# A change to a kernel

A Trainium2 kernel in Tile for eight cores. Each change is traced through the code before it is run; then its result is given, and at the end why.

## The inputs

From the reference program:

~~~python
D_MODEL = 1024
BATCH = 1
SEQ = 512
DEPTH = 2
D_MIX = D_MODEL
SB_HEAD_DIM = 64
SB_HEADS = (D_MIX // 2) // SB_HEAD_DIM
SB_WIDTH = SB_HEADS * SB_HEAD_DIM
SB_BLOCK = 128
GLA_HEADS = 4
GLA_DV = (D_MIX // 2) // GLA_HEADS
GLA_DK = GLA_DV // 2
GLA_K_WIDTH = GLA_HEADS * GLA_DK
GLA_V_WIDTH = GLA_HEADS * GLA_DV
GLA_RANK = 16
GLA_GATE_NORM = 16.0
GLA_CHUNK = 64
D_IN_PROJ = 3 * SB_WIDTH + 2 * GLA_K_WIDTH + 2 * GLA_V_WIDTH + GLA_RANK
N_GROUPS = 4
EXPERTS_PER_GROUP = 8
TOP_K_IN_GROUP = 2
D_EXPERT = 256
N_MOD = 6
EPS = 1e-6
kernel_name = "hybrid_sb_gla_hmoe_adaln"
_drawn_inputs = setup_float32
def setup_float32(seed: int = 0) -> dict:
    key = jax.random.key(0)
    ks = jax.random.split(key, 20)
    f32 = jnp.float32
    nrm = lambda k, shape, s: jax.random.normal(k, shape, f32) * s
    L, D = DEPTH, D_MODEL
    return {
        "x": nrm(ks[0], (BATCH, SEQ, D), 1.0),
        "c": nrm(ks[1], (BATCH, D), 1.0),
        "w_ada": nrm(ks[2], (L, D, N_MOD * D), 0.5 * D ** -0.5),
        "b_ada": nrm(ks[3], (L, N_MOD * D), 0.02),
        "norm_mix": 1.0 + nrm(ks[4], (L, D), 0.02),
        "norm_ffn": 1.0 + nrm(ks[5], (L, D), 0.02),
        "w_in": nrm(ks[6], (L, D, D_IN_PROJ), D ** -0.5),
        "w_gk2": nrm(ks[7], (L, GLA_RANK, GLA_K_WIDTH), GLA_RANK ** -0.5),
        "b_gk": 2.0 + nrm(ks[8], (L, GLA_K_WIDTH), 0.1),
        "q_gain": 1.0 + nrm(ks[9], (L, SB_HEAD_DIM), 0.02),
        "k_gain": 1.0 + nrm(ks[10], (L, SB_HEAD_DIM), 0.02),
        "gla_gain": 1.0 + nrm(ks[11], (L, GLA_DV), 0.02),
        "w_out": nrm(ks[12], (L, D_MIX, D), D_MIX ** -0.5),
        "w_router_grp": nrm(ks[13], (L, D, N_GROUPS), D ** -0.5),
        "b_router_grp": nrm(ks[14], (L, N_GROUPS), 0.01),
        "w_router_exp": nrm(ks[15], (L, D, N_GROUPS * EXPERTS_PER_GROUP), D ** -0.5),
        "b_router_exp": nrm(ks[16], (L, N_GROUPS * EXPERTS_PER_GROUP), 0.01),
        "w_gate": nrm(ks[17], (L, N_GROUPS, EXPERTS_PER_GROUP, D, D_EXPERT), D ** -0.5),
        "w_up": nrm(ks[18], (L, N_GROUPS, EXPERTS_PER_GROUP, D, D_EXPERT), D ** -0.5),
        "w_down": nrm(ks[19], (L, N_GROUPS, EXPERTS_PER_GROUP, D_EXPERT, D), D_EXPERT ** -0.5),
    }
def setup_float32(seed=0):
    import zlib
    import numpy as np
    out = dict(_drawn_inputs(seed))
    spreads = {}
    factors = {'norm_mix': 4.057,
     'norm_ffn': 3.149,
     'b_gk': 3.142,
     'q_gain': 8.0,
     'k_gain': 7.466,
     'gla_gain': 7.547,
     'b_router_grp': 5.635,
     'b_router_exp': 4.292}
    for name, (base, spread) in spreads.items():
        noise = np.random.default_rng([zlib.crc32(name.encode()), seed]).standard_normal(out[name].shape)
        drawn = base * np.exp(spread * noise) if base else spread * noise
        out[name] = __import__('jax').numpy.asarray(drawn.astype(out[name].dtype))
    for name, factor in factors.items():
        out[name] = (out[name] * factor).astype(out[name].dtype)
    return out
def setup_inputs():
    return {k: jnp.asarray(v).astype(jnp.bfloat16) for k, v in setup_float32(0).items()}
~~~

## The kernel

This version passes the check below. Parts that the changes do not touch are left out, as marked.

~~~python
import numpy as np
from concourse import mybir, bass
from concourse.kernels.custom_comms.mesh import (
    tile_mesh_allgather_device,
    tile_mesh_alltoall_device,
)
F32 = mybir.dt.float32
F16 = mybir.dt.float16
BF = mybir.dt.bfloat16
I32 = mybir.dt.int32
ACT = mybir.ActivationFunctionType
OP = mybir.AluOpType
AX = mybir.AxisListType
GROUPS = [list(range(8))]
ALL = ("core_a", "core_b", "hbm")
EPS = 1e-6
BIG = 1024.0
CAP = 64
def input_shard_spec():
    return {
        "c": (None, ALL),
        "w_ada": (None, ALL, None),
        "w_out": (None, None, ALL),
        "w_gate": (None, ("core_a", "core_b"), "hbm", None, None),
        "w_up": (None, ("core_a", "core_b"), "hbm", None, None),
        "w_down": (None, ("core_a", "core_b"), "hbm", None, None),
    }
# ... lines 28 to 51 left out
def kernel(tc, ins, outs):
    nc = tc.nc
    ve, te, gp, sy = nc.vector, nc.tensor, nc.gpsimd, nc.sync
# ... lines 55 to 60 left out
    ):
        def ps(dt=F32):
            n = 512 if dt == F32 else 1024
            return pp.tile([128, n], dt, name="ps", tag="ps")
        def after(later, earlier, sync=True):
            cls = mybir.DependencyClass.Sync if sync else mybir.DependencyClass.NoSync
            tc.add_manual_dep(
                later.ins, earlier.ins.name, mybir.DependencyInfo(cls, mybir.DependencyReason.DATA), reason="gate"
            )
        sc = nc.scalar
        act_set = sc.preload_act_table_set
        def warm(n, dep=None):
            p = ps()
            for i in range(n):
                m = te.matmul(p[:], wz[:, 0:128], wz[:], start=True, stop=True)
                if i == 0 and dep is not None:
                    after(m, dep)
        class Exchange:
            def __init__(self, outs_):
                self.cm = tc.collective(replica_groups=GROUPS, shared_outs=outs_, sems=len(outs_))
                self.cc = self.cm.__enter__()
                self.n = 0
            def send(self, o, i, kw):
                cc, n = self.cc, self.n
                self.n += 1
                inc = cc.remote_dma_broadcast_einops(o, i, remote_sem=cc.sems[n], **kw)
                cc.wait_inc(cc.sems[n], inc, acquire=[o])
            def close(self):
                self.cm.__exit__(None, None, None)
        AG = dict(repeat="R p f -> S p R f")
        A2A = dict(rearrange="R p S f -> S p R f")
        pid = sy.partition_id()
        pv = ve.partition_id()
        act_set("natural_log_exp_and_others")
        wz = pool.tile([128, 512], F16, name="wz")
        ve.memset(wz[:], 0.0)
        cb = pool.tile([128, 1], BF, name="cb")
        sy.dma_start(out=cb[:], in_=ins["c"][0].rearrange("(p o) -> p o", o=1))
        wa = [pool.tile([128, 6144], BF, name=f"wa{l}", tag=f"tW{l}") for l in range(2)]
        sy.dma_start(out=wa[0][:, 0:2048], in_=ins["w_ada"][0][:, 0:2048])
        tab = pool.tile([128, tab_np.shape[1]], F16, name="tab")
        sy.dma_start(out=tab[:, 0:128], in_=table[:, 0:128])
        T = {k: tab[:, o : o + n] for k, (o, n) in off.items()}
        xb = pool.tile([128, 4, 1024], BF, name="xb", tag="tC")
# ... lines 105 to 107 left out
        vecs = pool.tile([128, 128], BF, name="vecs")
# ... lines 109 to 120 left out
        gqk = [pool.tile([128, 2, 64], BF, name=f"gqk{l}") for l in range(2)]
        small = [pool.tile([128, 68], BF, name=f"small{l}") for l in range(2)]
        wrf = [pool.tile([128, 8, 36], BF, name=f"wrf{l}") for l in range(2)]
        brr = [pool.tile([1, 36], BF, name=f"brr{l}") for l in range(2)]
        def load_win(l):
            wi[l] = pool.tile([128, 8, 528], BF, name=f"wi{l}", tag="wi")
            w = ins["w_in"][l].rearrange("(k p) f -> p k f", p=128)
            hh = pid // 2
            half = pid % 2
            cols = [
                (0, pid * 64, 64),
                (64, 512 + pid * 64, 64),
                (128, 1024 + pid * 64, 64),
                (192, 2560 + pid * 64, 64),
                (256, 1536 + hh * 64, 64),
                (320, 1792 + hh * 64, 64),
                (384, 2048 + hh * 128 + half * 64, 64),
                (448, 2048 + hh * 128 + (1 - half) * 64, 64),
                (512, 3072, 16),
            ]
            for k0 in (0, 4):
                for o, s, n in cols:
                    kk = slice(k0, k0 + 4)
                    src = w[:, kk, s : s + n] if isinstance(s, int) else w[:, kk, bass.ds(s, n)]
                    sy.dma_start(out=wi[l][:, kk, o : o + n], in_=src)
        def load_small(l):
            s = small[l]
            hh = pid // 2
            gp.memset(s[0:64, 0:64], 0.0)
            sy.dma_start(out=s[0:16, 0:64], in_=ins["w_gk2"][l][:, bass.ds(hh * 64, 64)])
            sy.dma_start(out=s[16:17, 0:64], in_=ins["b_gk"][l : l + 1, bass.ds(hh * 64, 64)])
            sy.dma_start(out=gqk[l][:, 0], in_=ins["q_gain"][l : l + 1, :].to_broadcast([128, 64]))
            sy.dma_start(out=gqk[l][:, 1], in_=ins["k_gain"][l : l + 1, :].to_broadcast([128, 64]))
            sy.dma_start(out=s[32:48, 0:64], in_=ins["w_gk2"][l][:, bass.ds(hh * 64, 64)])
            sy.dma_start(
                out=s[64:128, 66:67],
                in_=ins["gla_gain"][l].rearrange("(p o) -> p o", o=1)[bass.ds((pid % 2) * 64, 64), :],
            )
        def load_router(l):
            g = ins["w_router_grp"][l].rearrange("(k p) f -> p k f", p=128)
            e = ins["w_router_exp"][l].rearrange("(k p) f -> p k f", p=128)
            sy.dma_start(out=wrf[l][:, :, 0:4], in_=g)
            sy.dma_start(out=wrf[l][:, :, 4:36], in_=e)
            sy.dma_start(out=brr[l][:, 0:4], in_=ins["b_router_grp"][l : l + 1, :])
            sy.dma_start(out=brr[l][:, 4:36], in_=ins["b_router_exp"][l : l + 1, :])
        def load_wout(l):
            wo[l] = pool.tile([128, 8, 128], BF, name=f"wo{l}", tag="wo")
            for h in range(2):
                sy.dma_start(
                    out=wo[l][h * 64 : h * 64 + 64],
                    in_=ins["w_out"][l][h * 512 : h * 512 + 512, :].rearrange("(r p) c -> p r c", p=64),
                )
        def load_exp(l, gate=None):
            wgu[l] = pool.tile([128, 4, 8, 512], BF, name=f"wgu{l}", tag="wgu")
            wd[l] = pool.tile([128, 4, 2, 1024], BF, name=f"wd{l}", tag="wd")
# ... lines 176 to 189 left out
        idf = pool.tile([128, 128], F32, name="idf")
        gp.tensor_copy(idf[:], T["ident"])
        idb = pool.tile([128, 128], BF, name="idb")
        gp.tensor_copy(idb[:], T["ident"])
        tricf = pool.tile([128, 258], F32, name="tricf")
# ... lines 195 to 197 left out
        onesf = pool.tile([128, 128], F32, name="onesf")
        gp.memset(onesf[:], 1.0)
        ones16 = pool.tile([128, 128], F16, name="ones16")
        gp.memset(ones16[:], 1.0)
        def rsqrt(out, in_, n, tmp):
            ve.tensor_scalar(tmp, in_, 1.0 / n, EPS, op0=OP.mult, op1=OP.add)
            sc.activation(tmp, tmp, ACT.Ln)
            sc.activation(out, tmp, ACT.Exp, scale=-0.5)
        csg = pool.tile([128, 2], F32, name="csg")
        c2 = pool.tile([128, 2], F16, name="c2")
# ... lines 208 to 211 left out
        ve.tensor_copy(c2[:, 0:1], csg[:, 1:2])
        ve.tensor_tensor(c2[:, 1:2], csg[:, 1:2], c2[:, 0:1], op=OP.subtract)
        mods = pool.tile([128, 2, 48], F32, name="mods")
        vT = pool.tile([128, 128], F32, name="vT")
        vT2 = vT[:].rearrange("p (l j) -> p l j", l=2)
        def gemv(name, jobs, dsts):
            n = len(jobs)
            p = ps()
            for i, (l, j) in enumerate(jobs):
                te.matmul(
                    p[:, 2 * i : 2 * i + 2], wa[l][:, j * 128 : (j + 1) * 128], c2[:], start=True, stop=True
                )
            mp = pool.tile([128, n], F32, name=f"mp{name}")
            mg = pool.tile([128, 8, n], F32, name=f"mg{name}")
            def send():
                ve.tensor_reduce(
                    mp[:], p[:, 0 : 2 * n].rearrange("p (n t) -> p n t", t=2), axis=AX.X, op=OP.add
                )
                tile_mesh_allgather_device(tc, mg[:], mp[:], "R p f -> S p R f", replica_groups=GROUPS)
            def finish():
                ms = pool.tile([128, n], F32, name=f"ms{name}")
                got = ve.tensor_reduce(ms[:], mg[:].rearrange("p r f -> p f r"), axis=AX.X, op=OP.add)
                o = 0
                for l, j0, j1 in dsts:
                    w = j1 - j0
                    ve.tensor_tensor(mods[:, l, j0:j1], ms[:, o : o + w], vT2[:, l, j0:j1], op=OP.add)
                    o += w
                return got
            return send, finish
        sendA, finA = gemv("A", [(0, j) for j in range(16)], [(0, 0, 16)])
        sendA()
        pvv = ps(BF)
        te.transpose(pvv[:, 0:128], vecs[:], idb[:])
        ve.tensor_copy(vT[:], pvv[:, 0:128])
        xTb = pool.tile([128, 8, 512], BF, name="xTb", tag="wd")
        ss0 = pool.tile([128, 4], F32, name="ss0")
        rs0 = pool.tile([128, 4], F32, name="rs0")
        rt0 = pool.tile([128, 4], F32, name="rt0")
# ... lines 250 to 255 left out
        for ts in ((0, 1), (2, 3)):
            for t in ts:
                if t < 2:
                    sqj = wk.tile([128, 1024], BF, name="sqj", tag="f2k", bufs=2)
# ... lines 260 to 266 left out
        Gm = pool.tile([128, 2, 8], F32, name="Gm")
        Gf = pool.tile([128, 2, 8], F32, name="Gf")
        def fullgain(dst, l, sc_chunk, nrm):
            ve.scalar_tensor_tensor(
                dst[:, l],
                mods[:, l, sc_chunk * 8 : sc_chunk * 8 + 8],
                1.0,
                vT2[:, l, nrm : nrm + 8],
                op0=OP.add,
                op1=OP.mult,
            )
        fullgain(Gm, 0, 1, 48)
        after(sy.dma_start(out=wa[0][:, 2048:6144], in_=ins["w_ada"][0][:, 2048:6144]), gotA)
# ... lines 280 to 284 left out
        p1 = pool.tile([128, 4, 512], F32, name="p1")
        shw = pool.tile([128, 528], F32, name="shw")
        sr0s, srn = [], []
        def shift_rows(l):
            sh2 = wk.tile([128, 8, 2], F16, name="sh2")
            ve.tensor_copy(sh2[:, :, 0], mods[:, l, 0:8])
            ve.tensor_tensor(sh2[:, :, 1], mods[:, l, 0:8], sh2[:, :, 0], op=OP.subtract)
            pa, pl = ps(), ps()
            for k in range(8):
                te.matmul(pa[0:2, :], sh2[:, k], wi[l][:, k, 0:512], start=k == 0, stop=k == 7)
            for k in range(8):
                te.matmul(pl[0:2, 0:16], sh2[:, k], wi[l][:, k, 512:528], start=k == 0, stop=k == 7)
            return pa, pl
        def shift_copy(sr):
            s16 = wk.tile([2, 2, 528], F16, name="sr")
            cp = ve.tensor_copy if not srn else sc.copy
            cp(s16[:, 0, 0:512], sr[0][0:2, :])
            cp(s16[:, 0, 512:528], sr[1][0:2, 0:16])
            ve.tensor_tensor(s16[:, 1, 0:512], sr[0][0:2, :], s16[:, 0, 0:512], op=OP.subtract)
            ve.tensor_tensor(s16[:, 1, 512:528], sr[1][0:2, 0:16], s16[:, 0, 512:528], op=OP.subtract)
            sr0s.append(s16)
            srn.append(1)
        def shift_bcast():
            s16 = sr0s.pop()
            pb_, pc = ps(), ps()
            for i in range(2):
                te.matmul(pb_[:], ones16[0:2, :], s16[:, i, 0:512], start=i == 0, stop=i == 1)
            for i in range(2):
                te.matmul(pc[:, 0:16], ones16[0:2, :], s16[:, i, 512:528], start=i == 0, stop=i == 1)
            sc.copy(shw[:, 0:512], pb_[:])
            sc.copy(shw[:, 512:528], pc[:, 0:16])
        sk = pool.tile([128, 8], F32, name="sk")
        sqk = pool.tile([128, 64], F32, name="sqk")
        qk32 = pool.tile([128, 2, 4, 64], F32, name="qk32")
        gate = pool.tile([128, 2, 256], F32, name="gate")
        ggb = []
        ly = [0]
        for l in range(2):
            g_ = pool.tile([128, 64], F32, name=f"ggb{l}")
            ggb.append(g_)
        def gains(l, gate=None):
            g0 = gp.tensor_scalar(ggb[l][:], gqk[l][:, 0], 0.125, None, op0=OP.mult)
            if gate is not None:
                after(g0, gate)
            gp.tensor_tensor(ggb[l][:], ggb[l][:], gqk[l][:, 1], op=OP.mult)
        gains(0)
        lrf = pool.tile([128, 4, 16], F32, name="lrf")
        lr2 = pool.tile([128, 4, 64], F16, name="lr2")
        gp.memset(lr2[:], 0.0)
        gp.memset(lr2[:, :, 16:17], 1.0)
        def evac1(t, pb, plr, rs):
            ve.scalar_tensor_tensor(
                p1[:, t, 0:512], pb[t][:], rs[:, t : t + 1], shw[:, 0:512], op0=OP.mult, op1=OP.add
            )
            if t < 3:
                evac2(t)
            for h in range(2):
                sc.activation(
                    sqk[:],
                    p1[:, t, h * 64 : h * 64 + 64],
                    ACT.Square,
                    accum_out=sk[:, 2 * t + h : 2 * t + h + 1],
                )
        def evac2(t):
            ve.tensor_tensor(qk32[:, 1, t], p1[:, t, 64:128], ggb[ly[0]][:], op=OP.mult)
            ve.tensor_scalar(gate[:, 1, t * 64 : t * 64 + 64], p1[:, t, 192:256], -30.0, None, op0=OP.max)
        def evac_lr(plr, rs):
            for t in range(4):
                ve.scalar_tensor_tensor(
                    lrf[:, t],
                    plr[:, t * 16 : t * 16 + 16],
                    rs[:, t : t + 1],
                    shw[:, 512:528],
                    op0=OP.mult,
                    op1=OP.add,
                )
        def split_lr():
            ve.tensor_copy(lr2[:, :, 0:16], lrf[:])
            ve.tensor_tensor(lr2[:, :, 32:48], lrf[:], lr2[:, :, 0:16], op=OP.subtract)
        hhi = pool.tile([128, 8, 512], F16, name="hhi", tag="tA")
        hlo = pool.tile([128, 8, 512], F16, name="hlo", tag="tB")
# ... lines 366 to 370 left out
        xT = pool.tile([128, 512], F32, name="xT")
        ve.tensor_copy(xT[:].unsqueeze(1), xTb[:, bass.ds(pv, 1), :])
        for t in (2, 3):
            sqj = wk.tile([128, 1024], BF, name="sqj", tag="f2k", bufs=2)
# ... lines 375 to 378 left out
        def proj0(k, t):
            for i, h in enumerate((hhi, hlo)):
                lh = h[:, k, t * 128 : (t + 1) * 128]
                te.matmul(pb[t][:], lh, wi[0][:, k, 0:512], start=k == 0 and i == 0, stop=k == 7 and i == 1)
                te.matmul(
                    plr[:, t * 16 : t * 16 + 16],
                    lh,
                    wi[0][:, k, 512:528],
                    start=k == 0 and t == 0 and i == 0,
                    stop=k == 7 and t == 3 and i == 1,
                )
# ... lines 390 to 402 left out
        warm(8)
        finB = [None]
        own = pool.tile([128, 2, 6], F32, name="own")
        ownG = pool.tile([128, 2, 2], F32, name="ownG")
        cst = pool.tile([128, 2, 36], F32, name="cst")
        wrof = pool.tile([128, 2, 36], BF, name="wrof")
        idb1 = pool.tile([128, 1], BF, name="idb1")
        gp.memset(idb1[:], 1.0)
        sf2 = pool.tile([128, 2, 8, 2], F16, name="sf2")
        def router_const(l):
            p = ps()
            for k in range(8):
                for i in range(2):
                    te.matmul(
                        p[:, 0:36],
                        sf2[:, l, k, i : i + 1].to_broadcast([128, 128]),
                        wrf[l][:, k],
                        start=k == 0 and i == 0,
                        stop=False,
                    )
            te.matmul(p[:, 0:36], ones16[0:1, :], brr[l][:], start=False, stop=True)
            sc.copy(cst[:, l], p[:, 0:36])
        def mods_send():
            send, finB[0] = gemv(
                "B",
                [(0, j) for j in range(16, 48)] + [(1, j) for j in range(48)],
                [(0, 16, 48), (1, 0, 48)],
            )
            return send
        def mods_finish():
            finB[0]()
            fullgain(Gm, 1, 1, 48)
            for l in range(2):
                fullgain(Gf, l, 4, 56)
            for l in range(2):
                ve.tensor_copy(
                    own[:, l, :].unsqueeze(2),
                    mods[:, l].rearrange("p (c d) -> p c d", c=6)[:, :, bass.ds(pv, 1)],
                )
                ve.tensor_copy(ownG[:, l, 0:1], Gm[:, l, bass.ds(pv, 1)])
                ve.tensor_copy(ownG[:, l, 1:2], Gf[:, l, bass.ds(pv, 1)])
            for l in range(2):
                ve.tensor_copy(wrof[:, l], wrf[l][:, bass.ds(pv, 1), :].rearrange("p a b -> p (a b)"))
                ve.tensor_copy(sf2[:, l, :, 0], mods[:, l, 24:32])
                ve.tensor_tensor(sf2[:, l, :, 1], mods[:, l, 24:32], sf2[:, l, :, 0], op=OP.subtract)
            load_win(1)
            load_small(1)
        def overflow(l, h, cnt, posm, cmb, rs, rT, ysend):
            with tc.If(cnt > CAP, preferred_fallthrough_block=False):
                pab = [ps(), ps()]
                pt_ = ps(F16)
                iot = wk.tile([128, CAP], F16, name="iot")
                ve.tensor_copy(iot[:], T["iota"])
                with tc.For_i(1, 512 // CAP, 1):
                    ve.tensor_scalar(iot[:], iot[:], float(CAP), None, op0=OP.add)
                    with tc.For_i(0, 4, 1) as e:
                        oh = wk.tile([128, 4, CAP], F16, name="ohx", tag="az", bufs=3)
                        ve.tensor_tensor(
                            oh[:],
                            iot[:].unsqueeze(1).to_broadcast([128, 4, CAP]),
                            posm[:]
                            .rearrange("p (t e) -> p t e", t=4)[:, :, bass.ds(e, 1)]
                            .to_broadcast([128, 4, CAP]),
                            op=OP.is_equal,
                        )
                        pw = wk.tile([128, 4, CAP], F16, name="pwx", tag="az", bufs=3)
                        ve.tensor_tensor(
                            pw[:], oh[:], cmb[:, :, bass.ds(e, 1)].to_broadcast([128, 4, CAP]), op=OP.mult
                        )
                        ve.tensor_tensor(
                            oh[:], oh[:], rs[:].unsqueeze(2).to_broadcast([128, 4, CAP]), op=OP.mult
                        )
                        xs = wk.tile([64, 1024], F16, name="xs", tag="qdT")
# ... lines 476 to 491 left out
                        xg = wk.tile([128, 8, CAP], F16, name="xgx", tag="az", bufs=3)
# ... lines 493 to 507 left out
                        si = wk.tile([64, 256], F32, name="six", tag="si", bufs=2)
                        sc.activation(si[:], p[0:64, 0:256], ACT.Silu)
                        act = wk.tile([64, 256], F16, name="actx", tag="act", bufs=2)
# ... lines 511 to 516 left out
                        aT = wk.tile([128, 2, 64], F16, name="aTx", tag="aT", bufs=2)
                        ve.tensor_copy(aT[:].rearrange("p f s -> p (f s)"), p[:, 0:128])
                        yc = wk.tile([64, 1024], F16, name="ycx", tag="kiT")
                        for n in range(2):
                            p = pab[n]
                            for f in range(2):
                                te.matmul(
                                    p[0:64, :],
                                    aT[:, f],
                                    wd[l][:, bass.ds(e, 1), f, n * 512 : (n + 1) * 512].rearrange(
                                        "p a n -> p (a n)"
                                    ),
# ... lines 529 to 535 left out
                        pst = wk.tile([64, 512], F16, name="pstx", tag="at16")
                        sc.copy(pst[:], p[0:64, 0:512])
                        for k in range(8):
# ... lines 539 to 545 left out
                            )
                            ve.tensor_tensor(ysend[:, h, k], ysend[:, h, k], p[:, 0:256], op=OP.add)
        for l in range(2):
            DT = F32 if l == 0 else F16
            idn = idf[:] if l == 0 else T["ident"]
            if l == 1:
                ly[0] = 1
                rs1 = pool.tile([128, 4], F32, name="rs1")
                ss = pool.tile([128, 4], F32, name="ss1")
# ... lines 555 to 577 left out
            if l == 0:
                ngains = []
                for i in range(2):
                    ng_ = pool.tile([128, 1], F32, name=f"ngain{i}")
                    ngains.append(ng_)
            ob_ = pool.tile([128, 4, 128], DT, name=f"obp{l}", tag="obp")
# ... lines 584 to 590 left out
            rk = wk.tile([128, 8], F32, name="rk")
# ... lines 592 to 597 left out
            lrT = wk.tile([64, 512], F16, name="lrT")
            sc.copy(lrT[:], pl[0:64, 0:512])
            U = gate
# ... lines 601 to 603 left out
            if l == 0:
                K2 = wk.tile([128, 4, 128], F16, name="K2")
                Q2 = wk.tile([128, 4, 192], F16, name="Q2")
# ... lines 607 to 613 left out
            else:
                qkn = wk.tile([128, 4, 128], F16, name="qkn")
# ... lines 616 to 638 left out
            if l == 0:
# ... lines 640 to 645 left out
                kT = wk.tile([128, 512], F16, name="kT")
                qT = wk.tile([128, 1024], F16, name="qT")
# ... lines 648 to 658 left out
            lg = wk.tile([128, 256], DT, name=f"lg{l}", tag="lg")
# ... lines 660 to 667 left out
            def score(i):
                n, parts = banks[i]
                z = ps()
                for kb, o in parts:
                    zr = z[:, o : o + 512 - kb * 128]
                    kc = slice(kb * 128, (kb + 1) * 128)
                    if l == 0:
                        te.matmul(zr, kT[:, kc], qT[:, kb * 128 : 512], start=True, stop=False)
                        te.matmul(zr, kT[0:64, kc], qT[0:64, 512 + kb * 128 : 1024], start=False, stop=True)
                    else:
                        te.matmul(zr, kT[0:64, kc], qT[0:64, kb * 128 : 512], start=True, stop=True)
                zs.append(z)
            azs = []
            def clamp(i):
                n = banks[i][0]
                az = wk.tile([128, 512], F32, name="az", tag="az", bufs=3)
                ve.tensor_scalar(az[:, 0:n], zs[i][:, 0:n], 30.0, None, op0=OP.min)
                azs.append(az)
            def softplus(i):
                n = banks[i][0]
                sc.activation(azs[i][:, 0:n], azs[i][:, 0:n], ACT.Exp)
                sc.activation(azs[i][:, 0:n], azs[i][:, 0:n], ACT.Ln, bias=1.0)
            sps = {}
            spt = {}
            def spmax_a(i):
                n = banks[i][0]
                sp = pool.tile([128, 512], F16, name=f"sp{i}_{l}", tag=f"sp{i}")
                ve.scalar_tensor_tensor(sp[:, 0:n], zs[i][:, 0:n], 1.0, azs[i][:, 0:n], op0=OP.mult, op1=OP.max)
                spt[i] = sp
            def spmax_b(i):
                sp = spt[i]
                parts = banks[i][1]
                dg = sp[:].rearrange("p (a b) -> p a b", a=2)[:, 0 : len(parts), 0:128]
                ve.tensor_tensor(
                    dg, dg, T["mdiag"].unsqueeze(1).to_broadcast([128, len(parts), 128]), op=OP.mult
                )
                for kb, o in parts:
                    sps[kb] = sp[:, o : o + 512 - kb * 128]
            ws = {}
            def suffix(i, mid=None):
# ... lines 708 to 719 left out
                w = pool.tile([128, 512], F16, name=f"w{i}_{l}", tag=f"w{i}")
# ... lines 721 to 739 left out
            dec = wk.tile([64, 8], F32, name="dec")
            e13 = wk.tile([128, 512], F32, name="e13", tag="f2k", bufs=2)
            e2 = wk.tile([128, 256], F32, name="e2")
# ... lines 743 to 747 left out
            qd = wk.tile([128, 256], F32, name="qd")
            ki = wk.tile([128, 256], F32, name="ki")
            kw = wk.tile([128, 256], DT, name=f"kw{l}", tag="kw")
# ... lines 751 to 756 left out
            if l == 0:
                gvt = lambda t: p1[:, t, 384:512]
                v32 = p1[:, :, 128:192]
                vhl = wk.tile([128, 2, 4, 64], F16, name="vhl")
# ... lines 761 to 763 left out
            else:
                gv = wk.tile([128, 4, 128], F16, name="gv")
                gp.tensor_copy(gv[:], p1[:, :, 384:512])
                v16 = wk.tile([128, 4, 64], F16, name="v16")
# ... lines 768 to 775 left out
            qdT = wk.tile([64, 512], F32, name="qdT")
            kiT = wk.tile([64, 512], F32, name="kiT")
# ... lines 778 to 782 left out
            else:
                qdm = wk.tile([64, 512], F16, name="qdm")
# ... lines 785 to 820 left out
            if l == 0:
                mp = mods_send()
            scT = wk.tile([128, 4, 128], DT, name=f"scT{l}", tag="scT")
            sts = [None]
            for n in range(1, 8):
                m = n - 1
                kvp = pkv[m % 2][0:64, (m // 2) * 128 : (m // 2 + 1) * 128]
                st = pool.tile([64, 128], DT, name=f"st{n}_{l}", tag=f"st{n}")
                if n == 1:
                    ve.tensor_copy(st[:], kvp)
                else:
                    ve.scalar_tensor_tensor(
                        st[:], sts[m][:], dec[:, m : m + 1], kvp, op0=OP.mult, op1=OP.add
                    )
                sts.append(st)
                if n == 1:
                    spmax_a(1)
# ... lines 838 to 850 left out
            du = pool.tile([128, len(vts), 4, 64], F16, name=f"du{l}", tag="du")
# ... lines 852 to 872 left out
            if l == 0:
                mp()
                ve.tensor_tensor(
                    du[:, 1].rearrange("p t d -> p (t d)"),
                    pdu[:, 0:256],
                    du[:, 0].rearrange("p t d -> p (t d)"),
                    op=OP.subtract,
                )
            stg = pool.tile([128, 2, 8, 74], F32, name="stg", tag="tW1")
            rT = pool.tile([128, 8, 512], F16, name="rT", tag="tC")
            rc = [
                pool.tile([128, 2, 8, 256], F16, name=f"rc{i}", tag="t" + "AB"[i])
                for i in range(2 if l == 0 else 1)
            ]
            xc = Exchange([r_[:, h] for h in range(2) for r_ in rc] + [stg[:, h] for h in range(2)] + [rT[:]])
            ob2 = wk.tile([128, 128], F32, name="ob2")
            so = wk.tile([128, 4], F32, name="so")
            ro = wk.tile([128, 4], F32, name="ro")
# ... lines 891 to 898 left out
            def obps(t):
                ve.scalar_tensor_tensor(
                    ob_[:, t, 64:128],
                    pobs[t // 2][:, (t % 2) * 128 : (t % 2) * 128 + 64],
                    ro[:, t : t + 1],
                    U[:, 1, t * 64 : t * 64 + 64],
                    op0=OP.mult,
                    op1=OP.mult,
                )
# ... lines 908 to 921 left out
            def po_add(n, kb):
                te.matmul(
                    po[0:64, kb * 128 : 512],
                    du[:, n, kb],
                    ws[kb],
                    start=False,
                    stop=kb == 0 and n == len(vts) - 1,
                )
# ... lines 930 to 938 left out
            chi = pool.tile([128, 512], F16, name="chi")
            sc.copy(chi[0:64, :], po[0:64, :])
            if l == 0:
                sc.activation(chi[64:128, :], pot[64:128, 0:512], ACT.Copy, scale=ngain[64:128, :])
            else:
                ve.tensor_scalar(chi[64:128, :], pot[64:128, 0:512], ngain[64:128, :], None, op0=OP.mult)
            srcs = [chi]
            if l == 0:
                clo = pool.tile([128, 512], F16, name="clo")
                ve.tensor_tensor(clo[0:64, :], po[0:64, :], chi[0:64, :], op=OP.subtract)
                ve.scalar_tensor_tensor(
                    clo[64:128, :],
# ... lines 951 to 953 left out
                    op0=OP.mult,
                    op1=OP.subtract,
                )
                srcs.append(clo)
            for h in range(2):
                for i in range(len(srcs)):
                    xc.send(rc[i][:, h], srcs[i][:, h * 256 : h * 256 + 256], AG)
            if l == 0:
                mods_finish()
            warm(16 if l == 0 else 10)
            alo = wk.tile([128, 512], F16, name="alo")
            x2 = wk.tile([128, 512], BF, name="x2b")
            a16 = wk.tile([128, 512], F16, name="a16")
            sts_ = wk.tile([128, 2, 74], F32, name="sts_")
            at16 = wk.tile([128, 512], F16, name="at16")
            pat = ps(F16)
            pys = [ps(), ps()]
            def outproj(h, i):
                for k in range(8):
                    te.matmul(
                        pys[h][:, 0:256],
                        wo[l][:, k],
                        rc[i][:, h, k],
                        start=i == 0 and k == 0,
                        stop=i == len(rc) - 1 and k == 7,
                    )
            def update(h):
                hs = slice(h * 256, h * 256 + 256)
                ve.scalar_tensor_tensor(
                    xT[:, hs], pys[h][:, 0:256], own[:, l, 2:3], xT[:, hs], op0=OP.mult, op1=OP.add
                )
                ve.tensor_scalar(a16[:, hs], xT[:, hs], ownG[:, l, 1:2], None, op0=OP.mult)
                sc.activation(x2[:, hs], xT[:, hs], ACT.Square)
                ve.scalar_tensor_tensor(
                    alo[:, hs], xT[:, hs], ownG[:, l, 1:2], a16[:, hs], op0=OP.mult, op1=OP.subtract
                )
            def stat(h):
                pst = ps()
                for j in range(2):
                    sl = slice((2 * h + j) * 128, (2 * h + j + 1) * 128)
                    te.matmul(pst[:, j * 37 + 36 : j * 37 + 37], x2[:, sl], idb1[:], start=True, stop=True)
                    te.matmul(pst[:, j * 37 : j * 37 + 36], a16[:, sl], wrof[:, l], start=True, stop=False)
                    te.matmul(pst[:, j * 37 : j * 37 + 36], alo[:, sl], wrof[:, l], start=False, stop=True)
                ve.tensor_copy(sts_[:, h], pst[:, 0:74])
                xc.send(stg[:, h], sts_[:, h], AG)
            for i in range(len(rc)):
                outproj(0, i)
            update(0)
            outproj(1, 0)
            stat(0)
            if len(rc) > 1:
                outproj(1, 1)
            update(1)
# ... lines 1007 to 1011 left out
            sc.copy(at16[:], pat[:, 0:512])
            xc.send(rT[:], at16[:], AG)
            xc.close()
            router_const(l)
            if l == 0:
                srp = shift_rows(1)
            lgt = wk.tile([128, 4, 37], F32, name="lgt")
            for h in range(2):
                red = ve.tensor_reduce(
                    lgt[:, 2 * h : 2 * h + 2].rearrange("p t f -> p (t f)"),
                    stg[:, h].rearrange("p r f -> p f r"),
                    axis=AX.X,
                    op=OP.add,
                )
            rs = wk.tile([128, 4], F32, name="rs")
            rst = wk.tile([128, 4], F32, name="rst")
            rsqrt(rs[:], lgt[:, :, 36], 1024.0, rst[:])
            warm(7, red)
            lo = wk.tile([128, 4, 36], F32, name="lo")
            ve.tensor_tensor(
                lo[:], lgt[:, :, 0:36], rs[:].unsqueeze(2).to_broadcast([128, 4, 36]), op=OP.mult
            )
            ve.tensor_tensor(lo[:], lo[:], cst[:, l].unsqueeze(1).to_broadcast([128, 4, 36]), op=OP.add)
            gm = wk.tile([128, 4], F32, name="gm")
            ve.tensor_reduce(gm[:], lo[:, :, 0:4], axis=AX.X, op=OP.max)
            pen = wk.tile([128, 4, 4], F32, name="pen")
            gmb = gm[:].unsqueeze(2).to_broadcast([128, 4, 4])
            ve.tensor_tensor(pen[:], lo[:, :, 0:4], gmb, op=OP.is_lt)
            em = wk.tile([128, 4, 32], F32, name="em")
# ... lines 1041 to 1048 left out
            emo = wk.tile([128, 4, 4], F32, name="emo")
            ve.tensor_copy(emo[:], em[:, :, bass.ds(pv * 4, 4)])
            m8 = wk.tile([128, 4, 8], F32, name="m8")
            for t in range(4):
                ve.max(m8[:, t], em[:, t])
            mk16 = wk.tile([128, 4, 4], F16, name="mk16")
# ... lines 1055 to 1070 left out
            posm = wk.tile([128, 16], F16, name="posm")
# ... lines 1072 to 1079 left out
            oh = wk.tile([128, 16, CAP], F16, name="oh", tag="az", bufs=3)
            ohs = [oh[:, 4 * t : 4 * t + 4] for t in range(4)]
            def oh_scale(t):
                ve.tensor_scalar(ohs[t], ohs[t], rs[:, t : t + 1], None, op0=OP.mult)
# ... lines 1084 to 1094 left out
            cmb = wk.tile([128, 4, 4], F32, name="cmb")
# ... lines 1096 to 1098 left out
            dm = wk.tile([128, 4], F32, name="dm")
            ve.tensor_tensor(dm[:], m8[:, :, 1], m8[:, :, 0], op=OP.subtract)
            gd = wk.tile([128, 4, 4], F32, name="gd")
            ve.tensor_tensor(gd[:], lo[:, :, 0:4], gmb, op=OP.subtract)
            ge = wk.tile([128, 4, 4], F32, name="ge")
# ... lines 1104 to 1106 left out
            gs = wk.tile([128, 4], F32, name="gs")
# ... lines 1108 to 1110 left out
            cw = wk.tile([128, 4], F32, name="cw")
# ... lines 1112 to 1114 left out
            cmr = wk.tile([128, 4, 4], F32, name="cmr")
# ... lines 1116 to 1118 left out
            xg = pool.tile([128, 8, 256], F16, name="xg", tag="tB")
# ... lines 1120 to 1138 left out
            cnf = wk.tile([128, 1], F32, name="cnf")
            ve.tensor_reduce(cnf[:], pcn[:, 0:4], axis=AX.X, op=OP.max)
            cni = wk.tile([128, 1], I32, name="cni")
            ve.tensor_copy(cni[:], cnf[:])
            PW = wk.tile([128, 16, CAP], F16, name="PW", tag="az", bufs=3)
# ... lines 1144 to 1152 left out
            def gate_up(pr, k0, k1, p):
                for k in range(k0, k1):
                    for h in range(2):
                        e = 2 * pr + h
                        te.matmul(
                            p[h * 64 : h * 64 + 64, :],
                            xg[:, k, e * 64 : (e + 1) * 64],
                            wgu[l][:, e, k],
                            start=k == 0,
                            stop=k == 7,
                        )
            def swiglu(p):
                si = wk.tile([128, 256], F32, name="si", bufs=2)
                sc.activation(si[:], p[:, 0:256], ACT.Silu)
                act = wk.tile([128, 256], F16, name="act", bufs=2)
                ve.tensor_tensor(act[:], si[:], p[:, 256:512], op=OP.mult)
                return act
            def act_t(act):
                pt = ps(F16)
                for f in range(2):
                    te.transpose(pt[:, f * 128 : (f + 1) * 128], act[:, f * 128 : (f + 1) * 128], T["ident"])
                aT = wk.tile([128, 2, 128], F16, name="aT", bufs=2)
                ve.tensor_copy(aT[:].rearrange("p f s -> p (f s)"), pt[:, 0:256])
                return aT
            def down(pr, aT):
                yc = wk.tile([128, 1024], F16, name="yc", bufs=2)
                for n in range(2):
                    p = ps()
                    for f in range(2):
                        for h in range(2):
                            te.matmul(
                                p[h * 64 : h * 64 + 64, :],
                                aT[:, f, h * 64 : (h + 1) * 64],
                                wd[l][:, 2 * pr + h, f, n * 512 : (n + 1) * 512],
                                start=f == 0,
                                stop=f == 1,
                            )
                    (sc.copy if n == 0 else ve.tensor_copy)(yc[:, n * 512 : (n + 1) * 512], p[:])
                ycs.append(yc)
# ... lines 1192 to 1200 left out
            PS = []
            for p2 in range(2):
# ... lines 1203 to 1209 left out
                s_ = pool.tile([128, 512], F16, name=f"PS{p2}")
                sc.copy(s_[:], p[:, 0:512])
                PS.append(s_)
            aT0 = act_t(act0)
            gate_up(1, 4, 8, pgb)
# ... lines 1215 to 1218 left out
            yrecv = pool.tile([128, 2, 8, 256], F16, name="yrecv", tag="tW1")
            ysend = pool.tile([128, 2, 8, 256], F16, name="ysend", tag="tW0")
            if l == 0:
                rA = pool.tile([128, 2, 8, 256], F16, name="rA", tag="tB")
                a16m = pool.tile([128, 512], F16, name="a16m")
                ssg = pool.tile([128, 8, 4], F32, name="ssg")
                ssp = pool.tile([128, 4], F32, name="ssp")
                x2 = wk.tile([128, 512], BF, name="x2b")
                outs_ = [rA[:, 0], rA[:, 1], ssg[:]]
            else:
                xo16 = pool.tile([128, 512], BF, name="xo16", tag="a16m")
                xf = pool.tile([128, 4, 128], BF, name="xf")
                ro_ = pool.tile([128, 4, 8, 128], BF, name="ro_", tag="tA")
                outs_ = [ro_[:, 2 * h : 2 * h + 2] for h in range(2)]
            xc = Exchange([yrecv[:, h] for h in range(2)] + outs_)
            def scatter(h, k2):
                p = ps()
                for k in (2 * k2, 2 * k2 + 1):
                    for pr in range(2):
                        te.matmul(
                            p[:, (k % 2) * 256 : (k % 2) * 256 + 256],
                            ycs[pr][:, k * 128 : (k + 1) * 128],
                            PS[pr][:, h * 256 : h * 256 + 256],
                            start=pr == 0,
                            stop=pr == 1,
                        )
                return p
            def scatter_copy(h, k2, p):
                (sc.copy if k2 % 2 else ve.tensor_copy)(
                    ysend[:, h, 2 * k2 : 2 * k2 + 2].rearrange("p k n -> p (k n)"), p[:]
                )
            def ysum(h):
                p = ps()
                for k in range(8):
                    te.matmul(p[:, 0:256], T["ident"], yrecv[:, h, k], start=k == 0, stop=k == 7)
                return p
            for k2 in range(4):
                scatter_copy(0, k2, scatter(0, k2))
            early = [scatter(1, 0), scatter(1, 1)]
            overflow(l, 0, cnt, posm, cmb, rs, rT, ysend)
            xc.send(yrecv[:, 0], ysend[:, 0], A2A)
            for k2 in range(4):
                scatter_copy(1, k2, early[k2] if k2 < 2 else scatter(1, k2))
            overflow(l, 1, cnt, posm, cmb, rs, rT, ysend)
            xc.send(yrecv[:, 1], ysend[:, 1], A2A)
            if l == 0:
                act_set("natural_log_exp_and_others")
            for h in range(2):
                hs = slice(h * 256, h * 256 + 256)
                p = ysum(h)
                ve.scalar_tensor_tensor(
                    (xT if l == 0 else xo16)[:, hs],
                    p[:, 0:256],
                    own[:, l, 5:6],
                    xT[:, hs],
                    op0=OP.mult,
                    op1=OP.add,
                )
                if l == 0:
                    if h == 0:
                        shift_bcast()
                    ve.tensor_scalar(a16m[:, hs], xT[:, hs], ownG[:, 1, 0:1], None, op0=OP.mult)
                    sc.activation(x2[:, hs], xT[:, hs], ACT.Square)
                    xc.send(rA[:, h], a16m[:, hs], AG)
                else:
                    pf = ps(BF)
                    for j in range(2):
                        t = 2 * h + j
                        te.transpose(pf[:, j * 128 : j * 128 + 128], xo16[:, t * 128 : (t + 1) * 128], idb[:])
                    last = sc.copy(xf[:, 2 * h : 2 * h + 2].rearrange("p t d -> p (t d)"), pf[:, 0:256])
                    xc.send(
                        ro_[:, 2 * h : 2 * h + 2],
                        xf[:, 2 * h : 2 * h + 2],
# ... lines 1292 to 1311 left out
~~~

## The check

Each version is built for the chip and then run in the instruction-level simulator with its race detector on. The run must end, and the outputs must be finite and agree with the reference within bounds. A version can fail by a data race, a semaphore race, a deadlock, NaN or inf, wrong values, a read of memory that it has not written, or a refusal by the build. The simulator fills memory that was never written with NaN and refuses most reads of bytes that still belong to an earlier tile. Tile gives a tile its slot at its first write; tiles of one tag take their slots in the order in which the code first writes them, while other ready work may be reordered; a deadlock over slots is found when the kernel is built.

## Change 1, to the kernel above

~~~diff
--- before.py
+++ after.py
@@ -223,11 +223,15 @@
                 )
             mp = pool.tile([128, n], F32, name=f"mp{name}")
             mg = pool.tile([128, 8, n], F32, name=f"mg{name}")
-            def send():
+            def send(x=None):
                 ve.tensor_reduce(
                     mp[:], p[:, 0 : 2 * n].rearrange("p (n t) -> p n t", t=2), axis=AX.X, op=OP.add
                 )
-                tile_mesh_allgather_device(tc, mg[:], mp[:], "R p f -> S p R f", replica_groups=GROUPS)
+                if x is None:
+                    tile_mesh_allgather_device(tc, mg[:], mp[:], "R p f -> S p R f", replica_groups=GROUPS)
+                else:
+                    x.send(mg[:], mp[:], AG)
+            send.out = mg
             def finish():
                 ms = pool.tile([128, n], F32, name=f"ms{name}")
                 got = ve.tensor_reduce(ms[:], mg[:].rearrange("p r f -> p f r"), axis=AX.X, op=OP.add)
@@ -400,7 +404,6 @@
         for t in range(4):
             evac1(t, pb, plr, rs0)
         evac_lr(plr, rs0)
-        warm(8)
         finB = [None]
         own = pool.tile([128, 2, 6], F32, name="own")
         ownG = pool.tile([128, 2, 2], F32, name="ownG")
@@ -422,31 +425,26 @@
                     )
             te.matmul(p[:, 0:36], ones16[0:1, :], brr[l][:], start=False, stop=True)
             sc.copy(cst[:, l], p[:, 0:36])
-        def mods_send():
-            send, finB[0] = gemv(
-                "B",
-                [(0, j) for j in range(16, 48)] + [(1, j) for j in range(48)],
-                [(0, 16, 48), (1, 0, 48)],
-            )
+        def mods_send(l):
+            if l == 0:
+                send, finB[0] = gemv("B", [(0, j) for j in range(16, 48)], [(0, 16, 48)])
+            else:
+                send, finB[0] = gemv("C", [(1, j) for j in range(48)], [(1, 0, 48)])
             return send
-        def mods_finish():
+        def mods_finish(l):
             finB[0]()
-            fullgain(Gm, 1, 1, 48)
-            for l in range(2):
-                fullgain(Gf, l, 4, 56)
-            for l in range(2):
-                ve.tensor_copy(
-                    own[:, l, :].unsqueeze(2),
-                    mods[:, l].rearrange("p (c d) -> p c d", c=6)[:, :, bass.ds(pv, 1)],
-                )
-                ve.tensor_copy(ownG[:, l, 0:1], Gm[:, l, bass.ds(pv, 1)])
-                ve.tensor_copy(ownG[:, l, 1:2], Gf[:, l, bass.ds(pv, 1)])
-            for l in range(2):
-                ve.tensor_copy(wrof[:, l], wrf[l][:, bass.ds(pv, 1), :].rearrange("p a b -> p (a b)"))
-                ve.tensor_copy(sf2[:, l, :, 0], mods[:, l, 24:32])
-                ve.tensor_tensor(sf2[:, l, :, 1], mods[:, l, 24:32], sf2[:, l, :, 0], op=OP.subtract)
-            load_win(1)
-            load_small(1)
+            if l == 1:
+                fullgain(Gm, 1, 1, 48)
+            fullgain(Gf, l, 4, 56)
+            ve.tensor_copy(
+                own[:, l, :].unsqueeze(2),
+                mods[:, l].rearrange("p (c d) -> p c d", c=6)[:, :, bass.ds(pv, 1)],
+            )
+            ve.tensor_copy(ownG[:, l, 0:1], Gm[:, l, bass.ds(pv, 1)])
+            ve.tensor_copy(ownG[:, l, 1:2], Gf[:, l, bass.ds(pv, 1)])
+            ve.tensor_copy(wrof[:, l], wrf[l][:, bass.ds(pv, 1), :].rearrange("p a b -> p (a b)"))
+            ve.tensor_copy(sf2[:, l, :, 0], mods[:, l, 24:32])
+            ve.tensor_tensor(sf2[:, l, :, 1], mods[:, l, 24:32], sf2[:, l, :, 0], op=OP.subtract)
         def overflow(l, h, cnt, posm, cmb, rs, rT, ysend):
             with tc.If(cnt > CAP, preferred_fallthrough_block=False):
                 pab = [ps(), ps()]
@@ -545,6 +543,9 @@
                                 stop=True,
                             )
                             ve.tensor_tensor(ysend[:, h, k], ysend[:, h, k], p[:, 0:256], op=OP.add)
+        mods_send(0)()
+        mods_finish0 = finB[0]
+        warm(5)
         for l in range(2):
             DT = F32 if l == 0 else F16
             idn = idf[:] if l == 0 else T["ident"]
@@ -818,8 +819,6 @@
                     te.matmul(
                         pdu[:, t * 64 : (t + 1) * 64], a_, b_, start=n == 0, stop=n == len(ops_) - 1
                     )
-            if l == 0:
-                mp = mods_send()
             scT = wk.tile([128, 4, 128], DT, name=f"scT{l}", tag="scT")
             sts = [None]
             for n in range(1, 8):
@@ -871,7 +870,6 @@
                     stop=n in (2, 3, 6, 7),
                 )
             if l == 0:
-                mp()
                 ve.tensor_tensor(
                     du[:, 1].rearrange("p t d -> p (t d)"),
                     pdu[:, 0:256],
@@ -884,7 +882,11 @@
                 pool.tile([128, 2, 8, 256], F16, name=f"rc{i}", tag="t" + "AB"[i])
                 for i in range(2 if l == 0 else 1)
             ]
-            xc = Exchange([r_[:, h] for h in range(2) for r_ in rc] + [stg[:, h] for h in range(2)] + [rT[:]])
+            outs_ = [r_[:, h] for h in range(2) for r_ in rc] + [stg[:, h] for h in range(2)] + [rT[:]]
+            if l == 0:
+                mp = mods_send(1)
+                outs_.append(mp.out[:])
+            xc = Exchange(outs_)
             ob2 = wk.tile([128, 128], F32, name="ob2")
             so = wk.tile([128, 4], F32, name="so")
             ro = wk.tile([128, 4], F32, name="ro")
@@ -959,8 +961,12 @@
                 for i in range(len(srcs)):
                     xc.send(rc[i][:, h], srcs[i][:, h * 256 : h * 256 + 256], AG)
             if l == 0:
-                mods_finish()
-            warm(16 if l == 0 else 10)
+                finB[0] = mods_finish0
+                mods_finish(0)
+                load_win(1)
+                load_small(1)
+                mp(xc)
+            warm(8 if l == 0 else 10)
             alo = wk.tile([128, 512], F16, name="alo")
             x2 = wk.tile([128, 512], BF, name="x2b")
             a16 = wk.tile([128, 512], F16, name="a16")
@@ -1014,6 +1020,7 @@
             xc.close()
             router_const(l)
             if l == 0:
+                mods_finish(1)
                 srp = shift_rows(1)
             lgt = wk.tile([128, 4, 37], F32, name="lgt")
             for h in range(2):
@@ -1259,13 +1266,16 @@
             xc.send(yrecv[:, 0], ysend[:, 0], A2A)
             for k2 in range(4):
                 scatter_copy(1, k2, early[k2] if k2 < 2 else scatter(1, k2))
+            pys2 = [ysum(0)]
             overflow(l, 1, cnt, posm, cmb, rs, rT, ysend)
             xc.send(yrecv[:, 1], ysend[:, 1], A2A)
             if l == 0:
                 act_set("natural_log_exp_and_others")
             for h in range(2):
                 hs = slice(h * 256, h * 256 + 256)
-                p = ysum(h)
+                if h == 1:
+                    pys2.append(ysum(1))
+                p = pys2[h]
                 ve.scalar_tensor_tensor(
                     (xT if l == 0 else xo16)[:, hs],
                     p[:, 0:256],
~~~

### Trace

1. The diff, hunk by hunk.
   - `gemv.send` takes an optional exchange `x`. With one it calls `x.send(mg[:], mp[:], AG)`. `send.out = mg` is attached.
   - `warm(8)` after `evac_lr` goes; `warm(5)` appears before the layer loop.
   - `mods_send(l)` splits the 80-column job into "B" (32 columns of `wa[0]`) and "C" (48 columns of `wa[1]`). Each call stores its finish in `finB[0]`.
   - `mods_finish(l)` handles one layer; `load_win(1)` and `load_small(1)` move to the caller.
   - Before the loop: `mods_send(0)()`, then `mods_finish0 = finB[0]`.
   - The old `mods_send()` and `mp()` in layer 0 go. `mp = mods_send(1)` comes just before `Exchange(outs_)`, whose list gains `mp.out[:]`.
   - After the `rc` sends: `finB[0] = mods_finish0`, `mods_finish(0)`, the two loads, `mp(xc)`, `warm(8)`.
   - After `router_const(l)`: `mods_finish(1)`, then `shift_rows(1)`.
   - `ysum(0)` moves ahead of the second `overflow`, held in `pys2`.

2. Does "B" have its operands before the loop? Its matmuls read `wa[0][:, 2048:6144]`, written by the `sy.dma_start` that follows `fullgain(Gm, 0, 1, 48)`, and `c2`, whose halves are both written by `ve` much earlier. These are tile dependencies, so the matmuls follow. Output columns run from `p[:, 0:2]` (i=0) through `p[:, 32:34]` (i=16) to `p[:, 62:64]` (i=31): 64 fp32 columns in one bank. Each is a single `start=True, stop=True` matmul. The Trainium skill's PSUM page says `first_mm` clears bits and not data, so finished columns survive the next start. "C" ends at column 96, also inside 512.

3. Semaphore count of the layer-0 exchange. `rc` gives 2 x 2 = 4 outputs, `stg` 2, `rT` 1, and now `mp.out` 1: eight, and `sems=len(outs_)` gives eight. Sends in order: four `rc` (n = 0 to 3), `mp(xc)` (n = 4), `stat(0)` (n = 5), the second stat, which falls in the left-out lines (n = 6), and `rT` (n = 7). `send` indexes by call count rather than list position, so C's place at the list's end is harmless. Each semaphore serves one send and one `wait_inc`. Layer 1 appends nothing and calls no `mp`.

4. Tag `tW1`: `wa[1]` and then `stg`. The last readers of `wa[1]` are C's matmuls, issued inside `mods_send(1)`, before `Exchange(outs_)` and before any write of `stg`. The release therefore depends on nothing later than those matmuls, and the slot question closes. The load of `wa[1]` is in left-out lines; its tile is the same one that the old job read.

5. PSUM for C: `p` is filled before the exchange and read by the `tensor_reduce` inside `mp(xc)`, after the `rc` sends. In between come `po` and `pot`, with `pobs` still read, and these allocations are in left-out lines, so the full count of live slots cannot be formed. The reduce itself needs only `p` and `mp`, no later PSUM tile. Whether eight slots suffice stays open.

6. Who owns `finB[0]` at each call? Executing the Python in order:
   - `finB = [None]`.
   - `mods_send(0)`: `send, finB[0] = gemv("B", ...)`, so the cell holds finish-B. Then `mods_finish0 = finB[0]` is also finish-B.
   - Layer 0, before the exchange: `mods_send(1)` sets the cell to finish-C.
   - After the `rc` sends: `finB[0] = mods_finish0`. The cell holds finish-B again, and no other name was bound to finish-C.
   - `mods_finish(0)` calls `finB[0]()`, finish-B, as intended. It writes `mods[:, 0, 16:48]`.
   - `mp(xc)` is the send closure of C; it fills `mgC` on every core and leaves the cell alone.
   - `mods_finish(1)` calls `finB[0]()`. Is this finish-C? The last assignment was `finB[0] = mods_finish0`, so it is finish-B a second time.

7. What the second finish-B does: `dsts` is `[(0, 16, 48)]`, so `w = 32` and it writes `mods[:, 0, 16:48]` again with the same sums. `mgB` is still intact, and the repeated tile `msB` merely takes its tag's next turn. The values for layer 0 do not change. `mgC` arrives, but no instruction reduces it.

8. Does anything else write `mods[:, 1]`? The printed writer of `mods` is the line in `finish`, `ve.tensor_tensor(mods[:, l, j0:j1], ...)`, with `l` from `dsts`. A's list is `(0, 0, 16)`, B's is `(0, 16, 48)`, and only C's is `(1, 0, 48)`. Finish-C never runs, so all 48 columns of layer 1 are unwritten. There is no memset of `mods` in the printed lines.

9. The first reader: `mods_finish(1)` goes on with `fullgain(Gm, 1, 1, 48)`, which reads `mods[:, 1, 8:16]`; `fullgain(Gf, 1, 4, 56)` reads `mods[:, 1, 32:40]`; the copy to `own[:, 1]` reads all six chunks; `sf2[:, 1]` reads 24:32. `mods` is a tile under its own name, so its bytes are not another tile's leftovers but the simulator's NaN fill. `(NaN + 1.0) * vT2` is NaN in `Gm[:, 1]`, and `ownG[:, 1]` copies it. `shift_rows(1)` puts `mods[:, 1, 0:8]` into `sh2` and the matmuls. Layer 1's `xT` update multiplies by `own[:, 1, 2:3]`, so the output is NaN as well.

10. Does layer 0 survive to that point? `mods_finish(0)` has `mods[:, 0, 0:48]` complete from A and B; `own[:, 0]`, `ownG[:, 0]`, `wrof[:, 0]` and `sf2[:, 0]` are written before `update(0)`, `stat(0)` and `router_const(0)`. Step 2's operands stand, so nothing there fails earlier.

11. `ysum(0)` before the second `overflow`: it reads `yrecv[:, 0]`, acquired by the first `send`, and holds one PSUM slot across a block that takes `pab` (2) and `pt_`. With `early` consumed by `scatter_copy`, the visible total stays small. `T["ident"]` and `yrecv` are SBUF operands, legal for the tensor engine.

12. Weighing. The lost finish-C is certain on every schedule, since it is fixed when the Python runs: `mods[:, 1]` is read without ever being written. The PSUM slot question of step 5 is only possible. Because unwritten SBUF holds NaN, the fault should surface as NaN, first in `Gm[:, 1]` or a neighbouring vector result and then in the output. An unwritten read is the cause behind it; the NaN is the expected symptom.

Verdict before the run: it produces NaN or inf (chance of passing: 3 in 100).

### Result

The version read memory that it had not written, or went out of bounds.

~~~text
concourse.bass_interp.WorkerFailure: Worker process crashed during simulation: 1 (exit code 1), 2 (exit code 1), 3 (exit code 1), 4 (exit code 1), 5 (exit code 1), 6 (exit code 1), 7 (exit code 1), 8 (exit code 1)
Worker 1 raised RuntimeError: Attempt to read data for sbuf tensor mods_186 (id: 29) accessed memory that's uninitialized
(The other workers' errors are in this exception's `raised`, and on stderr.)
~~~

## Trying a fix

Steps 6 to 9 found this fault. All eight workers stop on an uninitialized read of `mods_186` (id 29), which is the tile `mods`: `finB[0] = mods_finish0` drops C's finish, so `mods[:, 1]` is never written. The repair must keep that finish for `mods_finish(1)`.

~~~diff
--- before.py
+++ after.py
@@ -962,6 +962,8 @@
                     xc.send(rc[i][:, h], srcs[i][:, h * 256 : h * 256 + 256], AG)
             if l == 0:
+                mods_finish1 = finB[0]
                 finB[0] = mods_finish0
                 mods_finish(0)
+                finB[0] = mods_finish1
                 load_win(1)
                 load_small(1)
~~~

`mods_finish(1)` now reduces C's `mg` and writes all 48 columns of `mods[:, 1]` before `fullgain` and `shift_rows(1)` read them. The failing version was built and reached simulation, so its PSUM slots sufficed, and the patch adds no PSUM tile. It adds `msC`, 192 bytes per partition. What remains is a fault later in the run, such as a race around C's send or the moved `ysum(0)`, which the early stop could have hidden. Chance of passing: 88 in 100.

The patched version passed the check.

The run confirms that rebinding C's finish closes the fault under the check, and that nothing hidden behind it fails there; the patched version was not run on a chip. The patch cures the fault: `mods_finish(1)` now runs C's reduction and writes `mods[:, 1]`. It gives up nothing of the change. The wait that comes with it is the one the change intended: C's reduction reads C's `mg`, and `acquire=[o]` in `Exchange.send` makes that read wait for the count of C's send.

## Why change 1 failed

The deciding rule is the check's own: a version can fail by a read of memory that it has not written. Before the change one job protected these lines: its `dsts`, `[(0, 16, 48), (1, 0, 48)]`, let a single finish write both layers.

By the code a chip would be harmed too (not run): layer 1 would take its shift, gain and gate values from whatever those bytes hold.

The trace in hindsight. The cause is right, but the predicted outcome is not. Step 6 decided it: "no other name was bound to finish-C"; steps 7 and 8 complete it with the `dsts`.

Step 9 is false in "is NaN in `Gm[:, 1]`" and in "so the output is NaN as well", and step 12 in "the fault should surface as NaN" and "the NaN is the expected symptom": the simulator raised an error at the uninitialized read, so no NaN reached a result.

Recounted and sound: 64 columns for B, 96 for C, eight semaphores, 48 unwritten columns.

Step 3's second stat and step 5's PSUM count rest on left-out lines. The first result already settled step 5's doubt: a deadlock over slots is found when the kernel is built, and the failing version reached the simulation. The patched version adds no PSUM tile and passed, with C's `p` still held across the `rc` sends.

To carry over. When one job is split into two whose completion callbacks share a cell, execute the assignments in order and check that each callback is still reachable at its call, then that every slice read later has its writer. Under this check, a vector instruction's read of never-written SBUF is refused at the read, before a NaN can reach an output.
